# Re-pacing of the background weight-sum DMAs by weighted work instead of chunk index

A Trainium2 kernel in raw Bass, reviewed for correctness before it was run.

## The reference

~~~python
import jax, jax.numpy as jnp
from jax import lax
import numpy as np
D_MODEL = 1024
BATCH = 1
SEQ = 512
DEPTH = 2
CHUNK = 64
N_META = 16
EPS = 1e-6
GLA_HEADS = 4
GLA_DV = D_MODEL // 2 // GLA_HEADS
GLA_DK = GLA_DV // 2
GLA_LOWRANK = 16
GLA_TAU = 16.0
FOX_DH = 64
FOX_HEADS = D_MODEL // 2 // FOX_DH
Q_BLOCK = 128
FORGET_BIAS_INIT = 4.0
D_FF = 128 * (-(-8 * D_MODEL // (3 * 128)))
CONV_W = 3
GLA_WIDTH = GLA_HEADS * GLA_DV
FOX_WIDTH = FOX_HEADS * FOX_DH
MIX_WIDTH = GLA_WIDTH + FOX_WIDTH
IN_SIZES = (GLA_HEADS * GLA_DK, GLA_HEADS * GLA_DK, GLA_WIDTH, GLA_WIDTH, GLA_LOWRANK,
            FOX_WIDTH, FOX_WIDTH, FOX_WIDTH, FOX_HEADS)
N_IN = sum(IN_SIZES)
def rms_norm(x, g):
    xf = x.astype(jnp.float32)
    y = xf * lax.rsqrt(jnp.mean(xf * xf, axis=-1, keepdims=True) + EPS)
    return (y * g.astype(jnp.float32)).astype(x.dtype)
def chunk_kv_summary(k, v, log_a):
    log_b = jnp.cumsum(log_a, axis=3)
    log_end = log_b[:, :, :, -1:, :]
    u = jnp.einsum('bhntk,bhntv->bhnkv', k * jnp.exp(log_end - log_b), v)
    return u, jnp.exp(log_end[:, :, :, 0, :])
def gla_chunk_causal(q, k, v, log_a):
    B, L, H, _ = q.shape
    dv = v.shape[-1]
    n_chunks = (L - N_META) // CHUNK
    def split(t):
        t = jnp.transpose(t.astype(jnp.float32), (0, 2, 1, 3))
        d = t.shape[-1]
        return (t[:, :, :N_META].reshape(B, H, 1, N_META, d),
                t[:, :, N_META:].reshape(B, H, n_chunks, CHUNK, d))
    q_m, q_r = split(q)
    k_m, k_r = split(k)
    v_m, v_r = split(v)
    a_m, a_r = split(log_a)
    u_m, _ = chunk_kv_summary(k_m, v_m, a_m)
    s_meta = u_m[:, :, 0]
    u_r, decay_r = chunk_kv_summary(k_r, v_r, a_r)
    def step(s, inp):
        u_c, d_c = inp
        s = d_c[..., None] * s + u_c
        return s, s
    _, states = lax.scan(step, s_meta, (jnp.moveaxis(u_r, 2, 0), jnp.moveaxis(decay_r, 2, 0)))
    states = jnp.moveaxis(states, 0, 2)
    o_m = jnp.einsum('bhtk,bhkv->bhtv', q_m[:, :, 0], s_meta)
    o_r = jnp.einsum('bhntk,bhnkv->bhntv', q_r, states).reshape(B, H, n_chunks * CHUNK, dv)
    o = jnp.concatenate([o_m, o_r], axis=2)
    return jnp.transpose(o, (0, 2, 1, 3))
def forgetting_attention(q, k, v, log_f):
    B, L, H, dh = q.shape
    n_blk = -(-L // Q_BLOCK)
    pad = n_blk * Q_BLOCK - L
    c = jnp.cumsum(log_f.astype(jnp.float32), axis=1)
    c_k = jnp.transpose(c, (0, 2, 1))
    c_q = jnp.pad(c, ((0, 0), (0, pad), (0, 0)), mode='edge')
    q_pad = jnp.pad(q.astype(jnp.float32) * dh ** -0.5, ((0, 0), (0, pad), (0, 0), (0, 0)))
    q_blocks = jnp.moveaxis(q_pad.reshape(B, n_blk, Q_BLOCK, H, dh), 1, 0)
    c_blocks = jnp.moveaxis(jnp.transpose(c_q.reshape(B, n_blk, Q_BLOCK, H), (0, 1, 3, 2)), 1, 0)
    kf = k.astype(jnp.float32)
    vf = v.astype(jnp.float32)
    key_pos = jnp.arange(L)
    def block(inp):
        q_b, c_b, start = inp
        logits = (jnp.einsum('bqhd,bkhd->bhqk', q_b, kf)
                  + c_b[..., None] - c_k[:, :, None, :])
        q_pos = start + jnp.arange(Q_BLOCK)
        logits = jnp.where(key_pos[None, :] <= q_pos[:, None], logits, -jnp.inf)
        return jnp.einsum('bhqk,bkhd->bqhd', jax.nn.softmax(logits, axis=-1), vf)
    out = lax.map(block, (q_blocks, c_blocks, jnp.arange(n_blk) * Q_BLOCK))
    out = jnp.moveaxis(out, 0, 1).reshape(B, n_blk * Q_BLOCK, H, dh)
    return out[:, :L]
def conv_ffn(x, w_up, conv_w, conv_b, w_down):
    h = x @ w_up
    L = h.shape[1]
    hp = jnp.pad(h, ((0, 0), (CONV_W - 1, 0), (0, 0)))
    hc = conv_b
    for j in range(CONV_W):
        hc = hc + hp[:, j:j + L] * conv_w[j]
    u, g = jnp.split(hc, 2, axis=-1)
    return (jax.nn.silu(g) * u) @ w_down
def first_inputs(seed: int = 0) -> dict:
    key = jax.random.key(seed)
    ks = jax.random.split(key, 16)
    def nrm(k, shape, scale):
        return jax.random.normal(k, shape, jnp.float32) * scale
    return {
        'x': nrm(ks[0], (BATCH, SEQ, D_MODEL), 1.0),
        'meta_tokens': nrm(ks[1], (N_META, D_MODEL), 1.0),
        'attn_norm': 1.0 + nrm(ks[2], (DEPTH, D_MODEL), 0.02),
        'w_in': nrm(ks[3], (DEPTH, D_MODEL, N_IN), D_MODEL ** -0.5),
        'w_alpha_up': nrm(ks[4], (DEPTH, GLA_LOWRANK, GLA_HEADS * GLA_DK), GLA_LOWRANK ** -0.5),
        'b_alpha': nrm(ks[5], (DEPTH, GLA_HEADS * GLA_DK), 0.1),
        'b_forget': FORGET_BIAS_INIT + nrm(ks[6], (DEPTH, FOX_HEADS), 0.5),
        'gla_norm': 1.0 + nrm(ks[7], (DEPTH, GLA_WIDTH), 0.02),
        'fox_norm': 1.0 + nrm(ks[8], (DEPTH, FOX_WIDTH), 0.02),
        'w_out': nrm(ks[9], (DEPTH, MIX_WIDTH, D_MODEL), MIX_WIDTH ** -0.5),
        'ffn_norm': 1.0 + nrm(ks[10], (DEPTH, D_MODEL), 0.02),
        'w_up': nrm(ks[11], (DEPTH, D_MODEL, 2 * D_FF), D_MODEL ** -0.5),
        'conv_w': nrm(ks[12], (DEPTH, CONV_W, 2 * D_FF), CONV_W ** -0.5),
        'conv_b': nrm(ks[13], (DEPTH, 2 * D_FF), 0.02),
        'w_down': nrm(ks[14], (DEPTH, D_FF, D_MODEL), D_FF ** -0.5),
        'final_norm': 1.0 + nrm(ks[15], (D_MODEL,), 0.02),
    }
def first_block(x, meta_tokens, attn_norm, w_in, w_alpha_up, b_alpha, b_forget, gla_norm,
              fox_norm, w_out, ffn_norm, w_up, conv_w, conv_b, w_down, final_norm):
    B = x.shape[0]
    meta = jnp.broadcast_to(meta_tokens[None].astype(x.dtype), (B, N_META, D_MODEL))
    h = jnp.concatenate([meta, x], axis=1)
    L = h.shape[1]
    cuts = np.cumsum(IN_SIZES)[:-1].tolist()
    for i in range(DEPTH):
        xn = rms_norm(h, attn_norm[i])
        gq, gk, gv, gr, glr, fq, fk, fv, ff = jnp.split(xn @ w_in[i], cuts, axis=-1)
        log_a = jax.nn.log_sigmoid((glr @ w_alpha_up[i] + b_alpha[i]).astype(jnp.float32)) / GLA_TAU
        o_gla = gla_chunk_causal(gq.reshape(B, L, GLA_HEADS, GLA_DK) * GLA_DK ** -0.5,
                                 gk.reshape(B, L, GLA_HEADS, GLA_DK),
                                 gv.reshape(B, L, GLA_HEADS, GLA_DV),
                                 log_a.reshape(B, L, GLA_HEADS, GLA_DK)).astype(h.dtype)
        o_gla = rms_norm(o_gla, gla_norm[i].reshape(GLA_HEADS, GLA_DV)).reshape(B, L, GLA_WIDTH)
        o_gla = o_gla * jax.nn.silu(gr)
        log_f = jax.nn.log_sigmoid((ff + b_forget[i]).astype(jnp.float32))
        o_fox = forgetting_attention(fq.reshape(B, L, FOX_HEADS, FOX_DH),
                                     fk.reshape(B, L, FOX_HEADS, FOX_DH),
                                     fv.reshape(B, L, FOX_HEADS, FOX_DH), log_f).astype(h.dtype)
        o_fox = rms_norm(o_fox, fox_norm[i].reshape(FOX_HEADS, FOX_DH)).reshape(B, L, FOX_WIDTH)
        h = h + jnp.concatenate([o_gla, o_fox], axis=-1) @ w_out[i]
        h = h + conv_ffn(rms_norm(h, ffn_norm[i]), w_up[i], conv_w[i], conv_b[i], w_down[i])
    return rms_norm(h, final_norm)[:, N_META:]
DEPTH_2 = 1
N_HEADS = 8
HEAD_DIM = 128
ATTN_WIDTH = N_HEADS * HEAD_DIM
N_IDX_HEADS = 8
IDX_DIM = 64
TOPK_MAX = 256
CONV_WIDTH = D_MODEL
CONV_K = 3
D_FF_2 = ((8 * D_MODEL // 3 + 255) // 256) * 256
IDX_SCALE = (N_IDX_HEADS ** -0.5) * (IDX_DIM ** -0.5)
_PROJ_SIZES = [ATTN_WIDTH, ATTN_WIDTH, ATTN_WIDTH,
               N_IDX_HEADS * IDX_DIM, IDX_DIM, N_IDX_HEADS,
               CONV_WIDTH, CONV_WIDTH, CONV_WIDTH,
               D_MODEL, D_MODEL]
PROJ_WIDTH = int(sum(_PROJ_SIZES))
PROJ_SPLITS = [int(s) for s in np.cumsum(_PROJ_SIZES)[:-1]]
def rmsnorm(x, g):
    xf = x.astype(jnp.float32)
    y = xf * lax.rsqrt(jnp.mean(xf * xf, axis=-1, keepdims=True) + EPS)
    return (y * g.astype(jnp.float32)).astype(x.dtype)
def dsa_attention(q, k, v, q_idx, k_idx, w_idx):
    b, l = q.shape[0], q.shape[1]
    topk = min(TOPK_MAX, l // 4)
    n_blk = -(-l // Q_BLOCK)
    lp = n_blk * Q_BLOCK
    def pad(a):
        return jnp.pad(a, [(0, 0), (0, lp - l)] + [(0, 0)] * (a.ndim - 2))
    q, k, v, q_idx, k_idx, w_idx = (pad(a) for a in (q, k, v, q_idx, k_idx, w_idx))
    key_pos = jnp.arange(lp)
    def to_blocks(a):
        return jnp.moveaxis(a.reshape((b, n_blk, Q_BLOCK) + a.shape[2:]), 1, 0)
    def one_block(args):
        q_b, qi_b, w_b, start = args
        q_pos = start + jnp.arange(Q_BLOCK)
        visible = key_pos[None, :] <= q_pos[:, None]
        rel = jax.nn.relu(jnp.einsum('bthd,bsd->bths', qi_b, k_idx).astype(jnp.float32))
        score = jnp.einsum('bths,bth->bts', rel, w_b.astype(jnp.float32) * IDX_SCALE)
        score = jnp.where(visible[None], score, -jnp.inf)
        _, sel = lax.top_k(score, topk)
        k_sel = jax.vmap(lambda kb, ib: kb[ib])(k, sel)
        v_sel = jax.vmap(lambda vb, ib: vb[ib])(v, sel)
        valid = sel <= q_pos[None, :, None]
        logits = jnp.einsum('bthd,btkhd->bthk', q_b, k_sel).astype(jnp.float32) * (HEAD_DIM ** -0.5)
        logits = jnp.where(valid[:, :, None, :], logits, -jnp.inf)
        p = jax.nn.softmax(logits, axis=-1).astype(v_sel.dtype)
        return jnp.einsum('bthk,btkhd->bthd', p, v_sel)
    starts = jnp.arange(n_blk) * Q_BLOCK
    out = lax.map(one_block, (to_blocks(q), to_blocks(q_idx), to_blocks(w_idx), starts))
    out = jnp.moveaxis(out, 0, 1).reshape(b, lp, N_HEADS, HEAD_DIM)
    return out[:, :l]
def short_conv(u, w):
    return lax.conv_general_dilated(
        u, w[:, None, :].astype(u.dtype), window_strides=(1,), padding=[(CONV_K - 1, 0)],
        dimension_numbers=('NWC', 'WIO', 'NWC'), feature_group_count=u.shape[-1])
def second_inputs(seed: int = 0) -> dict:
    key = jax.random.key(seed)
    ks = jax.random.split(key, 16)
    f32 = jnp.float32
    nrm = lambda k, shape, scale: (jax.random.normal(k, shape, f32) * scale)
    gain = lambda k: 1.0 + 0.02 * jax.random.normal(k, (DEPTH_2, D_MODEL), f32)
    return {
        "x": nrm(ks[0], (BATCH, SEQ, D_MODEL), 1.0),
        "meta_tokens": nrm(ks[1], (N_META, D_MODEL), 1.0),
        "norm_mix_g": gain(ks[2]),
        "w_in": nrm(ks[3], (DEPTH_2, D_MODEL, PROJ_WIDTH), D_MODEL ** -0.5),
        "w_attn_out": nrm(ks[4], (DEPTH_2, ATTN_WIDTH, D_MODEL), ATTN_WIDTH ** -0.5),
        "conv_w": nrm(ks[5], (DEPTH_2, CONV_K, CONV_WIDTH), CONV_K ** -0.5),
        "w_conv_out": nrm(ks[6], (DEPTH_2, CONV_WIDTH, D_MODEL), CONV_WIDTH ** -0.5),
        "w_out": nrm(ks[7], (DEPTH_2, D_MODEL, D_MODEL), D_MODEL ** -0.5),
        "norm_ffn_g": gain(ks[8]),
        "w_gate": nrm(ks[9], (DEPTH_2, D_MODEL, D_FF_2), D_MODEL ** -0.5),
        "w_up": nrm(ks[10], (DEPTH_2, D_MODEL, D_FF_2), D_MODEL ** -0.5),
        "w_down": nrm(ks[11], (DEPTH_2, D_FF_2, D_MODEL), D_FF_2 ** -0.5),
        "norm_final_g": 1.0 + 0.02 * jax.random.normal(ks[12], (D_MODEL,), f32),
    }
def second_block(x, meta_tokens, norm_mix_g, w_in, w_attn_out, conv_w, w_conv_out, w_out,
              norm_ffn_g, w_gate, w_up, w_down, norm_final_g):
    b = x.shape[0]
    meta = jnp.broadcast_to(meta_tokens[None].astype(x.dtype), (b, N_META, x.shape[-1]))
    h = jnp.concatenate([meta, x], axis=1)
    l = h.shape[1]
    for i in range(DEPTH_2):
        a = rmsnorm(h, norm_mix_g[i])
        proj = a @ w_in[i]
        q, k, v, qi, ki, wi, cu, cb, cc, ga, gb = jnp.split(proj, PROJ_SPLITS, axis=-1)
        y_attn = dsa_attention(q.reshape(b, l, N_HEADS, HEAD_DIM),
                               k.reshape(b, l, N_HEADS, HEAD_DIM),
                               v.reshape(b, l, N_HEADS, HEAD_DIM),
                               qi.reshape(b, l, N_IDX_HEADS, IDX_DIM), ki, wi)
        y_attn = y_attn.reshape(b, l, ATTN_WIDTH) @ w_attn_out[i]
        y_conv = (cb * short_conv(cc * cu, conv_w[i])) @ w_conv_out[i]
        mixed = jax.nn.sigmoid(ga) * y_attn + jax.nn.sigmoid(gb) * y_conv
        h = h + mixed @ w_out[i]
        f = rmsnorm(h, norm_ffn_g[i])
        h = h + (jax.nn.silu(f @ w_gate[i]) * (f @ w_up[i])) @ w_down[i]
    out = rmsnorm(h, norm_final_g)
    return out[:, N_META:]
def setup_inputs(seed=0):
    out = dict(first_inputs(seed))
    for name, value in second_inputs(seed + 1).items():
        if name != "x":
            out[name + "_2"] = value
    return out
def reference(
    x, meta_tokens, attn_norm, w_in, w_alpha_up, b_alpha, b_forget, gla_norm, fox_norm, w_out,
    ffn_norm, w_up, conv_w, conv_b, w_down, final_norm, meta_tokens_2, norm_mix_g_2, w_in_2,
    w_attn_out_2, conv_w_2, w_conv_out_2, w_out_2, norm_ffn_g_2, w_gate_2, w_up_2, w_down_2,
    norm_final_g_2,
):
    x = first_block(
        x, meta_tokens, attn_norm, w_in, w_alpha_up, b_alpha, b_forget, gla_norm, fox_norm,
        w_out, ffn_norm, w_up, conv_w, conv_b, w_down, final_norm,
    )
    return second_block(
        x, meta_tokens_2, norm_mix_g_2, w_in_2, w_attn_out_2, conv_w_2, w_conv_out_2, w_out_2,
        norm_ffn_g_2, w_gate_2, w_up_2, w_down_2, norm_final_g_2,
    )
_drawn_inputs = setup_inputs
def setup_inputs(seed=0):
    import zlib
    import numpy as np
    out = dict(_drawn_inputs(seed))
    spreads = {}
    factors = {'gla_norm': 3.904, 'norm_mix_g_2': 2.725, 'norm_ffn_g_2': 11.273, 'norm_final_g_2': 8.027}
    for name, (base, spread) in spreads.items():
        noise = np.random.default_rng([zlib.crc32(name.encode()), seed]).standard_normal(out[name].shape)
        drawn = base * np.exp(spread * noise) if base else spread * noise
        out[name] = __import__('jax').numpy.asarray(drawn.astype(out[name].dtype))
    for name, factor in factors.items():
        out[name] = (out[name] * factor).astype(out[name].dtype)
    return out
~~~

## The kernel before

This version passed the check below.

Parts that the change does not touch are left out, as marked.

~~~python
from collections import deque
from contextlib import ExitStack
from itertools import zip_longest
import numpy as np
import concourse.bass as bass
from concourse import mybir
F32 = mybir.dt.float32
F32R = mybir.dt.float32r
BF16 = mybir.dt.bfloat16
ALU = mybir.AluOpType
ACT = mybir.ActivationFunctionType
AX = mybir.AxisListType
D = 1024
L = 528
NM = 16
EPS = 1e-6
BIG = 1e30
DFF = 2816
NFF = DFF // 128
TOK = [(0, 16), (16, 128), (144, 128), (272, 128), (400, 128)]
FULL = [(0, 0, 264), (1, 264, 264)]
REAL = [(0, 16, 512)]
TAPS = [(0, 12, 258), (1, 270, 258)]
HALVES = [(0, 272), (272, 256)]
NR = 4
NW = 2
WMAX = 11 * 128
QSCALE = 128 ** -0.5
IDX_SCALE = (8 ** -0.5) * (64 ** -0.5)
TOPK = 132
GATES = 3
WARM = 16
SEVEN = {0: 4, 1: 4, 2: 3}
STAGE = {0: (0, 264), 1: (12, 258), 2: (16, 256)}
SMALL = (0, 4, 5, 1, 6, 7, 2, 8, 9, 3, 10)
SUMS = (5, (1, 5)), (6, (5, 3)), (4, (6, 2)), (7, (5, 3))
EVERY = 5
RATE_STATE, RATE_OUT, RATE_FOX, RATE_INDEX, RATE_HEADS = 0.5, 0.75, 0.8, 0.33, 0.62
LNEXP = "natural_log_exp_and_others"
def by_seven(first):
    out, pairs = [], list(range(first, 11))
    if pairs:
        out += [(pairs[0], 1), (pairs[0], 2), (pairs[0], 5)]
    for n, jj in enumerate(pairs):
        if n + 2 < len(pairs):
            nx = pairs[n + 1]
            out += [(jj, 6), (nx, 1), (jj, 7), (nx, 2), (nx, 5), (jj, 3), (jj, 4)]
        elif n + 2 == len(pairs):
            nx = pairs[n + 1]
            out += [(jj, 6), (nx, 1), (jj, 7), (nx, 2), (nx, 5), (jj, 3), (nx, 6), (jj, 4), (nx, 7), (nx, 3), (nx, 4)]
    return out
def tiles():
    out = []
    def fm(role, name, layer, c0, nk=8, k0=0, cols=128):
        out.append(((name, layer, k0, nk, [(c0, cols)]), role))
    def tm(role, name, layer, c0, cols):
        step = 1024 // cols
        for k in range(0, 8, step):
            out.append(((name, layer, k, step, [(c0, cols)]), role + (k // step,)))
    def gated(f, half, u, g, pair, extra):
        name, layer, c0 = u
        plain = SEVEN[f] * (1 - half) if f in SEVEN else 11
        for jj in range(plain):
            fm(pair + (half, jj) + extra[0], name, layer, c0 + 128 * (11 * half + jj))
            fm(extra[2] + (half, jj) + extra[1], g[0], g[1], g[2] + 128 * (11 * half + jj))
        for jj, p in by_seven(plain):
            of, k0 = {1: (u, 0), 2: (u, 4), 5: (g, 0), 6: (g, 4), 7: (g, 0), 4: (u, 4), 3: (g, 4)}[p]
            fm(("seven", f, half, jj, p), of[0], of[1], of[2] + 128 * (11 * half + jj), nk=4, k0=k0)
    for l in range(2):
        gates = ("w_in", l, 0, 8, [(3088, 8), (1536, 16), (None, 8)]), ("ffglr", l)
        if l:
            out.append(gates)
        fm(("gq", l, 0), "w_in", l, 0)
        if not l:
            out.append(gates)
        fm(("gq", l, 1), "w_in", l, 128)
        tm(("gk", l), "w_in", l, 256, 256)
        tm(("gv", l), "w_in", l, 512, 512)
        tm(("fv", l), "w_in", l, 2576, 512)
        for p in range(4):
            if p >= 2:
                for h in (2 * p - 4, 2 * p - 3):
                    fm(("gr", l, h), "w_in", l, 1024 + 128 * h)
            fm(("fk", l, p), "w_in", l, 2064 + 128 * p)
            fm(("fq", l, p), "w_in", l, 1552 + 128 * p)
        for j in range(6):
            fm(("part", l, j), "w_out", l, 128 * j, nk=6)
        for j in range(6, 8):
            fm(("whole", l, j), "w_out", l, 128 * j)
        for j in range(6):
            fm(("out", l, j), "w_out", l, 128 * j, nk=2, k0=6)
        for half in range(2):
            gated(l, half, ("w_up", l, 0), ("w_up", l, DFF), ("up", l), ((0,), (1,), ("up", l)))
            for j in range(8):
                fm(("down", l, half, j), "w_down", l, 128 * j, nk=11, k0=11 * half)
    out.append((("w_in_2", 0, 0, 8, [(3584, 72)]), ("ki",)))
    for j in range(4):
        fm(("qi", j), "w_in_2", 0, 3072 + 128 * j)
    for j in range(8):
        fm(("cu", j), "w_in_2", 0, 3656 + 128 * j)
        fm(("cc", j), "w_in_2", 0, 5704 + 128 * j)
        fm(("cb", j), "w_in_2", 0, 4680 + 128 * j)
    tm(("vv", 0), "w_in_2", 0, 2048, 512)
    tm(("vv", 1), "w_in_2", 0, 2560, 512)
    for j in range(8):
        fm(("gb", j), "w_in_2", 0, 7752 + 128 * j)
        fm(("yc", j), "w_conv_out_2", 0, 128 * j)
    for h in range(8):
        fm(("dk", h), "w_in_2", 0, 1024 + 128 * h)
        fm(("dq", h), "w_in_2", 0, 128 * h)
        if h >= GATES:
            fm(("ga", h - GATES), "w_in_2", 0, 6728 + 128 * (h - GATES))
    for j in range(8 - GATES, 8):
        fm(("ga", j), "w_in_2", 0, 6728 + 128 * j)
    for j in range(8):
        fm(("ya", j), "w_attn_out_2", 0, 128 * j)
    for j in range(8):
        fm(("mo", j), "w_out_2", 0, 128 * j)
    for half in range(2):
        gated(2, half, ("w_up_2", 0, 0), ("w_gate_2", 0, 0), ("u2",), ((), (), ("g2",)))
        for j in range(8):
            fm(("d2", half, j), "w_down_2", 0, 128 * j, nk=11, k0=11 * half)
    return out
def chunk_plan():
    return ENTRIES
VEC = {}
def vec_plan():
    cols, at = [], 0
    def add(key, name, index, n):
        nonlocal at
        VEC[key] = at
        cols.append((name, index, n))
        at += -(-n // 128)
    for l in range(2):
        add(("attn", l), "attn_norm", (l,), 1024)
        add(("ffn", l), "ffn_norm", (l,), 1024)
        add(("gla", l), "gla_norm", (l,), 512)
        add(("fox", l), "fox_norm", (l,), 512)
        for t in range(3):
            add(("cw", l, t), "conv_w", (l, t), 2 * DFF)
        add(("cb", l), "conv_b", (l,), 2 * DFF)
        add(("bf", l), "b_forget", (l,), 8)
    add("final", "final_norm", (), 1024)
    add("mix2", "norm_mix_g_2", (0,), 1024)
    for t in range(3):
        add(("cw2", t), "conv_w_2", (0, t), 1024)
    add("ffn2", "norm_ffn_g_2", (0,), 1024)
    add("final2", "norm_final_g_2", (), 1024)
    return cols, at
PLAN = tiles()
ROLE = [role for _, role in PLAN]
SIZE = [nk * sum(n for _, n in cols) for (_, _, _, nk, cols), _ in PLAN]
WIDE = [sum(n for _, n in cols) for (_, _, _, _, cols), _ in PLAN]
AT = {role: i for i, role in enumerate(ROLE)}
TOKEN_MAJOR = ("gk", "gv", "fv", "vv")
PARTS = {"ki": FULL, "cu": TAPS, "cc": TAPS, "dk": FULL}
REALS = ("qi", "cb", "gb", "yc", "dq", "ga", "ya", "mo", "u2", "g2", "d2")
def parts_of(role):
    if role[0] in REALS or role[:2] == ("down", 1):
        return REAL
    if role[:2] == ("up", 1):
        return TAPS
    return PARTS.get(role[0], FULL)
def places():
    place, was, n = {}, {}, 0
    last, k = [-1] * (NW * WMAX), 0
    for i, role in enumerate(ROLE):
        if role[0] in ("out", "ffglr"):
            continue
        if role[0] == "seven":
            if ROLE[i - 1][0] != "seven":
                run = 1
                while ROLE[i + run][0] == "seven":
                    run += 1
                k = -run % 5
            at, k, n = 512 * k, (k + 1) % 5, n + n % 2
        else:
            at, n = WMAX * (n % NW), n + 1
        place[i] = at
        size = 512 if role[0] == "seven" else WMAX
        before = max(last[at:at + size])
        if before >= 0:
            was[i] = before
        last[at:at + size] = [i] * size
    return place, was
def raw_places():
    at, before, ring, count, n, k = {}, {}, {}, {}, 0, 0
    last, times = [-1] * (NR * WMAX), {}
    for i, role in enumerate(ROLE):
        if role[0] == "seven":
            if n % NR != NR - 1:
                n += NR - 1 - n % NR
            at[i], size, ring[i] = 512 * k, 512, SMALL[k]
            k = (k + 1) % 11
        else:
            at[i], size, ring[i] = WMAX * (n % NR), WMAX, n % NR
            n += 1
        times[ring[i]] = times.get(ring[i], 0) + 1
        count[i] = times[ring[i]]
        before[i] = max(last[at[i]:at[i] + size])
        last[at[i]:at[i] + size] = [i] * size
    return at, before, ring, count
def weight_places():
    entries, at, sums_at, made, ready, size, sums = [], {}, {}, [], {}, 0, 0
    for i, (entry, role) in enumerate(PLAN):
        if role[0] != "seven":
            at[i] = size
            entries.append(entry)
            size += 128 * SIZE[i]
        elif ROLE[i - 1][0] != "seven":
            f, half, first = role[1:4]
            pairs = range(first, 11)
            block = 65536 * len(pairs)
            blocks = {}
            for p in (1, 5, 2, 3):
                blocks[p] = size, False
                for jj in pairs:
                    entries.append(PLAN[AT["seven", f, half, jj, p]][0])
                    if p != 5:
                        at[AT["seven", f, half, jj, p]] = size
                    size += 65536
            own = blocks[5]
            for p, (base, more) in SUMS:
                base = own if p == 7 else blocks[base]
                more = own if p == 5 else blocks[more]
                made.append((sums, block, base, False))
                made.append((sums, block, more, True))
                blocks[p] = sums, True
                for jj in pairs:
                    c = AT["seven", f, half, jj, p]
                    at[c], ready[c] = sums, len(made)
                    sums += 65536
    return entries, at, made, ready, sums
PLACE, WAS = places()
RAWAT, RAWWAS, RING, LOADED = raw_places()
ENTRIES, WEIGHT_AT, MADE, READY, SUMS_SIZE = weight_places()
def schedule():
    steps = []
    state = {"split": 0, "next": 0, "spread": False, "made": 0}
    rests, held, todo = [], [], deque()
    done = set()
    def step(*what):
        steps.append(what)
    def background(i):
        if state["made"] < len(MADE) and i >= EVERY * state["made"] + 2:
            step("make", state["made"])
            state["made"] += 1
    def take():
        i = state["next"]
        state["next"] += 1
        background(i)
        drain()
        splits = []
        while state["split"] < len(PLAN):
            c = state["split"]
            if ROLE[c][0] == "out" or WAS.get(c, -1) >= i:
                break
            n = 2 if state["spread"] and SIZE[c] >= 768 else 1
            splits += [("split", c, q, n) for q in range(n)]
            state["split"] += 1
        later = [("rest", i, q) for i in rests for q in range(REST_PARTS.get(ROLE[i][0], 1))]
        rests.clear()
        if state["spread"]:
            for pair in zip_longest(later, splits):
                todo.extend(x for x in pair if x)
        else:
            todo.extend(splits + later)
            drain()
        return i
    def drip():
        if todo:
            what = todo.popleft()
            step(*what)
            if what[0] == "rest" and what[2] == REST_PARTS.get(ROLE[what[1]][0], 1) - 1:
                after_rest(what[1])
    def drain():
        while todo:
            drip()
    def flush():
        drain()
        todo.extend(("rest", i, q) for i in rests for q in range(REST_PARTS.get(ROLE[i][0], 1)))
        rests.clear()
        drain()
    def after_rest(i):
        role = ROLE[i]
        done.add(role)
        if role[0] == "down" and role[2] == 1:
            if role[1] == 0:
                prep(("attn", 1), role[3])
                step("xm", 1, role[3])
            else:
                step("prepmid", role[3])
        elif role[0] == "mo":
            prep(("ffn2",), role[1])
        elif role[0] == "d2" and role[1] == 1:
            step("sq", ("final",), role[2])
        elif role[0] == "gr":
            done.add(("mix", role[2]))
        elif role[0] == "qi":
            step("normed", 2 * role[1])
            step("normed", 2 * role[1] + 1)
    def prep(key, j):
        step("prep", key, j)
        step("sq", key, j)
    def let_go():
        for h in held:
            step("evac", h)
            done.add(("out of", ROLE[h]))
            rests.append(h)
        held.clear()
    def fm(hook=None, at=1, hold=False, before={}, early=()):
        i = take()
        for what in early:
            drip()
            step(*what)
        if early:
            let_go()
        nk = PLAN[i][0][3]
        for k in range(nk):
            if hook and k == at:
                step(*hook)
            if k in before:
                step(*before[k])
            step("mm", i, k, k + 1)
            if k < nk - 1:
                yield
        held.append(i)
        if not hold:
            let_go()
        yield
    def tm(hook=None):
        name = ROLE[state["next"]][0]
        n = 2 if name == "gk" else 4
        for c in range(n):
            i = take()
            for j in range(5):
                step("tm", i, j)
                if hook and c == j == 0:
                    step(*hook)
                    done.add(hook)
                if c == n - 1:
                    step("tmout", i, j)
                yield
        done.add(ROLE[i][:-1])
    def run(fg, bg=(), rate=lambda: 1.0):
        due, back, alive = 0.0, iter(bg), True
        for _ in fg:
            drip()
            due += rate()
            while alive and due >= 1.0:
                due -= 1.0
                try:
                    if next(back) == "blocked":
                        due = 0.0
                except StopIteration:
                    alive = False
        flush()
        for _ in back:
            pass
        state["spread"] = False
    pieces = deque()
    def seven():
        last = ()
        while ROLE[state["next"]][0] == "seven":
            i = state["next"]
            _, f, half, jj, p = ROLE[i]
            if ROLE[i - 1][0] != "seven":
                flush()
            state["next"] += 1
            background(i)
            while state["split"] < len(PLAN) and WAS.get(state["split"], -1) < i and ROLE[state["split"]][0] != "out":
                step("split", state["split"], 0, 1)
                state["split"] += 1
            if pieces:
                step(*pieces.popleft())
            if half == 0 and ROLE[i - 1][0] != "seven":
                last = deque(last_operands(f))
            if last:
                step(*last.popleft())
                step(*last.popleft())
            step("prod7", f, half, jj, p)
            step({1: "p1st", 2: "c11", 5: "p5th", 6: "u2nd", 7: "c22", 3: "c12", 4: "c21"}[p], f, half, jj)
            if p == 3 and f < 2:
                pieces.append(("conv7", f, half, jj, 1))
            if p == 4:
                pieces.extend([("conv7", f, half, jj, 0)] if f < 2 else [])
                pieces.extend(("%s7" % what, f, half, jj) for what in ("silu", "gate", "hidh", "hidl"))
            yield
        while pieces:
            step(*pieces.popleft())
        yield
    def operands(f):
        out = [("norm7", f, j) for j in range(8)] + [("high7", f, 1), ("low7", f, 1), ("high7", f, 2), ("low7", f, 2)]
        for p in 5, 6:
            out += [("sum7", f, p), ("high7", f, p), ("low7", f, p)]
        return out + [("sum7", f, 7), ("sum7", f, 3)]
    def last_operands(f):
        return [(kind, f, p) for p in (7, 3, 4) for kind in ("high7", "low7")]
    def short_split():
        assert ROLE[state["split"]][0] == "out"
        step("split", state["split"], 0, 1)
        state["split"] += 1
    def attention(l):
        step("zeros", l)
        state["spread"] = True
        whole = AT["whole", l, 6]
        late = []
        def fg():
            if l:
                first = take()
                step("ffp", l)
                step("ffc", l)
                yield from fm(hook=("rms", ("attn", l)), at=7, hold=True)
                held.clear()
                yield from fm(before={1: ("ffsel", l), 3: ("evac", first), 5: ("evac", first + 1)})
            else:
# ... lines 417 to 428 left out
            for role in ("gr", 0), ("gr", 1), ("fk", 2), ("fq", 2), ("gr", 2), ("gr", 3), ("fk", 3), ("fq", 3):
                assert ROLE[state["next"]] == (role[0], l, role[1])
                while role[0] == "fk" and ("pair", role[1] - 2) not in done:
                    yield
# ... lines 433 to 453 left out
            for k in range(7):
# ... lines 455 to 457 left out
                yield
            state["next"] += 1
            for k in range(7):
                step("mm", whole + 1, k, k + 1)
# ... lines 462 to 560 left out
        for j in range(6):
            i = state["next"]
            state["next"] += 1
            assert ROLE[i] == ("out", l, j)
            for k in range(2):
                step("mm", i, k, k + 1)
            if j in (0, 2):
                step("split", state["split"], 0, 1)
                state["split"] += 1
            step("evac", i)
            if j:
# ... lines 572 to 574 left out
    def ffn_conv(l):
        step("pads", l)
        def fg():
            for half in range(2):
                made = operands(l) if l in SEVEN and not half else []
                for jj in range(11 if l not in SEVEN else SEVEN[l] * (1 - half)):
                    first = half + jj == 0
                    now, made = ([], made) if first else (made[:8], made[8:])
                    yield from fm(hold=first, before={k: ("add", ("ffn", l), k) for k in range(1, 8)} if first else
                                  dict(enumerate(now[0:4], 2)))
                    yield from fm(hook=("rms", ("ffn", l)) if first else None, at=5, before=dict(enumerate(now[4:8], 2)))
                assert not made
                if l in SEVEN:
                    if l and not half:
                        step("meta2")
                    yield from seven()
                for _ in range(8):
                    yield from fm()
        run(fg())
    def index_and_conv():
        step("idxpads")
        state["spread"] = True
        def fg():
            yield from fm(hook=("rmsmid",), at=7, hold=True)
# ... lines 599 to 608 left out
            for _ in range(16):
                yield from fm()
        base = state["next"]
        def bg():
            while ("qi", 3) not in done or state["next"] < base + 6:
                yield "blocked"
            for i in range(4):
# ... lines 616 to 627 left out
    def heads():
        state["spread"] = True
        def fg():
            for h in range(8):
# ... lines 632 to 666 left out
    def ffn_gate():
        def fg():
            for half in range(2):
                made = operands(2) if 2 in SEVEN and not half else []
                for jj in range(11 if 2 not in SEVEN else SEVEN[2] * (1 - half)):
                    first = half + jj == 0
                    now, made = ([], made) if first else (made[:16], made[16:])
                    yield from fm(hold=first, before=dict(enumerate(now[0:8])))
                    yield from fm(hook=("rms", ("ffn2",)) if first else None, before=dict(enumerate(now[8:16])))
                assert not made
                if 2 in SEVEN:
                    yield from seven()
                for _ in range(8 - half):
                    yield from fm()
# ... lines 681 to 699 left out
    for j in range(8):
        step("prep", ("attn", 0), j)
        if j in (0, 3):
            step("split", 0, j // 3, 2)
        step("xm", 0, j)
    step("gains")
    step("split", 1, 0, 1)
    for j in range(8):
        step("sq", ("attn", 0), j)
        if j in (3, 5):
            step("split", 2, j // 4, 2)
        if j % 2:
            step("add", ("attn", 0), j // 2 + 1)
    for j in range(5, 8):
        step("add", ("attn", 0), j)
    state["split"] = 3
    for l in range(2):
        attention(l)
# ... lines 718 to 728 left out
BY_POOL = (2, 5)
REST_PARTS = {"gr": 3, "cc": 2, "cb": 2}
STEPS = schedule()
# ... lines 732 to 737 left out
NTH = ordinals()
# ... lines 739 to 746 left out
for _s in STEPS:
    if _s[0] == "split":
        SPLIT_DONE.setdefault(_s[1], []).append(NTH[_s])
        if ROLE[_s[1]][0] != "ffglr":
            _n += 1
            HIGH_DONE.setdefault(_s[1], []).append(_n)
LOAD_AT = {}
for _i in range(len(PLAN)):
    if RAWWAS[_i] >= 0:
        LOAD_AT.setdefault(RAWWAS[_i], []).append(_i)
OPERAND = count_of(("prep", "prepmid", "mixin", "attin"))
# ... lines 758 to 766 left out
SQ_ADD = square_adds()
def banks():
    out, g = {}, 0
    for i, role in enumerate(ROLE):
        if role[0] == "seven":
            first = AT[role[:4] + (1,)]
            if i == first:
# ... lines 774 to 784 left out
BANK = banks()
FIRST = {"ffglr", "ki"}
SUMS_DVE = count_of(("c11", "c22", "c12"))
SUMS_ACT = count_of(("p1st", "p5th", "u2nd", "c21"))
SUMS_IN = count_of(("norm7", "sum7"))
# ... lines 790 to 818 left out
class Signals:
    def __init__(self, nc, ctx):
        def new(name):
            return ctx.enter_context(nc.semaphore(name))
# ... lines 823 to 865 left out
        self.mixed, self.m_lo, self.final = new("mixed"), new("m_lo"), new("final")
        self.final_pool, self.made = new("final_pool"), new("made")
        self.consts, self.pool, self.sel, self.meta_pool = new("consts"), new("pool"), new("sel"), new("meta_pool")
        self.kzero, self.idxzero, self.vzero = new("kzero"), new("idxzero"), new("vzero")
class Memory:
    def __init__(self, nc, ctx, nvec):
        def sb(name, shape, dt=F32, c=ctx):
            return c.enter_context(nc.sbuf_tensor(name, shape, dt))
# ... lines 874 to 897 left out
        self.G = [ctx.enter_context(nc.psum_tensor(f"G{i}", [128, 2, 512], F32)) for i in range(2)]
        self.X = ctx.enter_context(nc.psum_tensor("X", [128, 4, 512], F32))
# ... lines 900 to 1025 left out
    def psum(self, i, rows=slice(0, 128)):
        parts, g = parts_of(ROLE[i]), self.pair(i)
        return g[rows, :, 0:parts[0][2]] if len(parts) == 2 else g[rows, 0, 0:parts[0][2]]
def split_view(ap, parts):
    return halves(ap) if len(parts) == 2 else ap
RMS = count_of(("rms", "rmsmid"))
RTOK = {("attn", 0): 1, ("attn", 1): 2, ("mid",): 3}
TM_LAST = [i for i, role in enumerate(ROLE) if role[0] in TOKEN_MAJOR and (i + 1 == len(PLAN) or ROLE[i + 1][:-1] != role[:-1])]
TM_CHUNK = {i: n + 1 for n, i in enumerate(i for i, role in enumerate(ROLE) if role[0] in TOKEN_MAJOR)}
TM_NTH = {ROLE[i][:-1]: n + 1 for n, i in enumerate(TM_LAST)}
def pe_program(nc, m, s):
    e = nc.tensor
    X = m.X
# ... lines 1039 to 1075 left out
    def wait_weights(i, k):
        nk, n = PLAN[i][0][3], len(SPLIT_DONE[i])
        if k % (nk // n if n > 1 else nk) == 0:
            e.wait_ge(s.w_lo, SPLIT_DONE[i][k * n // nk])
    def mm(i, ka, kb):
# ... lines 1081 to 1084 left out
        M = min(w, 128)
# ... lines 1086 to 1112 left out
    def prod7(f, half, jj, p):
        i, key = AT["seven", f, half, jj, p], (f, half, jj)
        g, n = BANK[i], STAGE[f][1]
        out = X[:, 2 + g, 0:n] if p == 2 else m.G[g][:, 1 if p in (5, 3) else 0, 0:n]
# ... lines 1117 to 1260 left out
    BLOCKS = ((0,), (1, 2), (3, 4))
# ... lines 1262 to 1330 left out
    def fs(l, w):
# ... lines 1332 to 1354 left out
        for at, mt in diagonal:
            for hh in range(2):
                done = e.matmul(X[:, hh, at:at + mt], m.identb[:, :], m.trib[:, 0:mt], start=False, stop=True,
                                skip_group_check=True)
                if (at, mt) == diagonal[-1]:
# ... lines 1360 to 1375 left out
    def fo(l, w):
# ... lines 1377 to 1390 left out
        for q, (j, t, at, nq, first, last) in enumerate(tiles):
            for hh in range(2):
                c = 128 * p + 64 * hh
                done = e.matmul(X[64 * hh:64 * hh + 64, 3, at:at + nq], m.fv[:, j, c:c + 64],
                                m.PT[:, 2 * (n % 2) + hh, t, 0:nq], start=first, stop=last)
                if q == len(tiles) - 1:
                    done.then_inc(s.fo, 1)
    def nsum(l, p, q):
# ... lines 1399 to 1480 left out
def act_program(nc, m, s, XT):
    e = nc.scalar
    X = m.X
    own = Tally(s.act)
    table = {"set": None}
    BLOCKS = ((0,), (1, 2), (3, 4))
    def lnexp():
        if table["set"] != "lnexp":
            e.preload_act_table_set(LNEXP)
            table["set"] = "lnexp"
    def split(i, q, parts):
        c = slice(q * SIZE[i] // parts, (q + 1) * SIZE[i] // parts)
        if ROLE[i][0] == "ffglr":
# ... lines 1494 to 1503 left out
    def prep(key, j):
# ... lines 1505 to 1516 left out
        t0 = NM if key == ("ffn2",) else 0
        operand_high(m.aH[:, j, t0:L], m.hT[:, j, t0:L], m.vc(key if len(key) == 2 else "ffn2", j))
    def sq(key, j):
        t0 = NM if key in (("ffn2",), ("final",)) else 0
# ... lines 1521 to 1717 left out
    def high7(f, p):
        e.wait_ge(s.seven_in, SUMS_IN["norm7", f, 7] if p in (1, 2, 4) else SUMS_IN["sum7", f, p])
        if p in (7, 3, 4):
            e.wait_ge(s.chunk, AT["seven", f, 0, SEVEN[f], 1])
        e.activation(m.seven_operand(f, p)[0], m.seven_source(f, p), ACT.Copy).then_inc(s.seven_hi, 1)
    def p1st(f, half, jj):
        i, n, nth = AT["seven", f, half, jj, 1], STAGE[f][1], nth7(f, half, jj)
        e.wait_ge(s.chunk, i + 1)
        if f == 2:
# ... lines 1727 to 1731 left out
    def p5th(f, half, jj):
        i, n, nth = AT["seven", f, half, jj, 5], STAGE[f][1], nth7(f, half, jj)
        e.wait_ge(s.chunk, i + 1)
        if f == 2 and nth >= 2:
            e.wait_ge(s.hid_lo, nth - 1)
        e.activation(m.pair_out(f, jj, 1)[:, n:2 * n], m.G[BANK[i]][:, 1, 0:n], ACT.Copy).then_inc(s.sums_act, 1)
    def u2nd(f, half, jj):
        i, n = AT["seven", f, half, jj, 6], STAGE[f][1]
        e.wait_ge(s.chunk, i + 1)
        e.activation(m.pair_out(f, jj, 1)[:, 0:n], m.G[BANK[i]][:, 0, 0:n], ACT.Copy).then_inc(s.sums_act, 1)
    def c21(f, half, jj):
        i, n = AT["seven", f, half, jj, 4], STAGE[f][1]
        e.wait_ge(s.chunk, i + 1)
        e.activation(m.pair_out(f, jj, 0)[:, n:2 * n], m.G[BANK[i]][:, 0, 0:n], ACT.Copy).then_inc(s.sums_act, 1)
# ... lines 1746 to 1800 left out
    def gz(l, bk):
        n = 3 * l + bk + 1
        js = BLOCKS[bk]
        mt, w = TOK[js[0]][1], 256 * len(js)
        tv = m.S[0:mt, 0:6, :, :].rearrange("p a b c -> p (a b c)")[:, 512 * bk:512 * bk + w]
        e.wait_ge(s.gz, n)
# ... lines 1807 to 1812 left out
    def gb(l, bk):
        n = 3 * l + bk + 1
        js = BLOCKS[bk]
        mt, w = TOK[js[0]][1], 256 * len(js)
        tv = m.S[0:mt, 0:6, :, :].rearrange("p a b c -> p (a b c)")[:, 512 * bk:512 * bk + w]
        e.wait_ge(s.gb, n)
# ... lines 1819 to 1917 left out
    lnexp()
    parts = {"high7": high7, "p1st": p1st, "p5th": p5th, "u2nd": u2nd, "c21": c21, "conv7": conv7, "silu7": silu7, "hidh7": hidh7, "split": split, "prep": prep, "xm": xm, "gains": gains, "ffc": ffc, "sq": sq, "rms": rms, "prepmid": prepmid, "last": last, "rmshalf": rmshalf, "rmsmid": rmsmid, "rmsend": rmsend, "midln": midln, "midexp": midexp,
             "tmout": tmout, "rest": rest, "evac": evac, "mixin": mixin, "attin": attin, "gz": gz, "gb": gb, "gdec": gdec,
             "go": go, "gn": gn, "fsum": fsum, "ft": ft, "fs": fs, "fo": fo, "nsq": nsq, "nsum": nsum, "is": iscore, "dt": dt,
# ... lines 1922 to 1939 left out
def dve_program(nc, m, s):
    e = nc.vector
    X = m.X
    own = Tally(s.dve)
    BLOCKS = ((0,), (1, 2), (3, 4))
    def split(i, q, parts):
        c = slice(q * SIZE[i] // parts, (q + 1) * SIZE[i] // parts)
        if ROLE[i][0] == "ffglr":
# ... lines 1948 to 1970 left out
    def prep(key, j):
        if key == ("attn", 0) and j == 0:
            e.wait_ge(s.inputs, 32)
        t0 = NM if key == ("ffn2",) else 0
        operand_low(("prep", key, j), m.aL[:, j, t0:L], m.hT[:, j, t0:L], m.vc(key if len(key) == 2 else "ffn2", j),
                    m.aH[:, j, t0:L])
    def prepmid(j):
# ... lines 1978 to 2266 left out
    def c11(f, half, jj):
        i, n = AT["seven", f, half, jj, 2], STAGE[f][1]
        out = m.pair_out(f, jj, 0)[:, 0:n]
        e.wait_ge(s.sums_act, SUMS_ACT["p1st", f, half, jj])
        e.wait_ge(s.chunk, i + 1)
        e.tensor_tensor(out, out, X[:, 2 + BANK[i], 0:n], ALU.add).then_inc(s.sums_dve, 1)
    def c22(f, half, jj):
        i, n = AT["seven", f, half, jj, 7], STAGE[f][1]
        out = m.pair_out(f, jj, 1)[:, n:2 * n]
        e.wait_ge(s.sums_act, SUMS_ACT["p5th", f, half, jj])
        e.wait_ge(s.chunk, i + 1)
        e.tensor_tensor(out, out, m.G[BANK[i]][:, 0, 0:n], ALU.add).then_inc(s.sums_dve, 1)
    def c12(f, half, jj):
        i, n = AT["seven", f, half, jj, 3], STAGE[f][1]
        out = m.pair_out(f, jj, 1)[:, 0:n]
        e.wait_ge(s.sums_act, SUMS_ACT["u2nd", f, half, jj])
# ... lines 2283 to 2312 left out
    def last(half):
        i = len(PLAN) - 1
        c = slice(NM + 256 * half, NM + 256 * half + 256)
        e.wait_ge(s.chunk, i + 1 + half)
# ... lines 2317 to 2332 left out
    def gz(l, bk):
        n = 3 * l + bk + 1
        js = BLOCKS[bk]
        mt, w = TOK[js[0]][1], 256 * len(js)
        tv = m.S[0:mt, 0:6, :, :].rearrange("p a b c -> p (a b c)")[:, 512 * bk:512 * bk + w]
        e.wait_ge(s.gz_ln, n)
        e.scalar_tensor_tensor(out=flat(m.la[0:mt, js[0]:js[0] + len(js), :]), in0=X[0:mt, bk, 0:w], scalar=0.0, in1=tv,
                               op0=ALU.min, op1=ALU.subtract).then_inc(s.la, 1)
    def gb(l, bk):
        n = 3 * l + bk + 1
        js = BLOCKS[bk]
        mt, w = TOK[js[0]][1], 256 * len(js)
        tv = m.S[0:mt, 0:6, :, :].rearrange("p a b c -> p (a b c)")[:, 512 * bk:512 * bk + w]
        kv = flat(m.gk[0:mt, js[0]:js[0] + len(js), :])
        e.wait_ge(s.gb_exp, n)
        if bk == 0:
# ... lines 2349 to 2499 left out
    parts = {"norm7": norm7, "sum7": sum7, "low7": low7, "c11": c11, "c22": c22, "c12": c12, "conv7": conv7, "gate7": gate7,
             "hidl7": hidl7, "split": split, "gains": gains, "prep": prep, "prepmid": prepmid, "mixin": mixin, "attin": attin, "sq": sq, "add": add,
             "rmsmid": rmsmid, "midln": midln, "rtok": rtok, "tmout": tmout, "evac": evac, "rest": rest, "normed": normed, "last": last, "store": store,
             "pads": pads, "gz": gz, "gb": gb, "gst": gst, "gn": gn, "fsum": fsum, "fs": fs, "fmeta": fmeta, "fn": fn, "ftail": ftail,
# ... lines 2504 to 2507 left out
def pool_program(nc, m, s, CS, W, SU):
# ... lines 2509 to 2544 left out
    def zeros(l):
# ... lines 2546 to 2550 left out
        before[:] = [s.kzero, l + 1]
    def make(n):
        to, size, (at, of_sums), add = MADE[n]
        out = SU[to:to + size].rearrange("(p n) -> p n", p=128)
        block = (SU if of_sums else W)[at:at + size].rearrange("(p n) -> p n", p=128)
        if n:
            e.wait_ge(s.made, 16 * n)
        if add:
            e.dma_start(out, block, accum_op=ALU.add, max_dma_last_dim=8192).then_inc(s.made, 16)
        else:
            e.dma_start(out, block).then_inc(s.made, 16)
    def fsum(l):
        ordered()
# ... lines 2564 to 2611 left out
    for t in range(4):
        for c, n, row in (0, 8, 0), (32, 16, 8):
# ... lines 2614 to 2619 left out
            else:
                done.then_inc(*own.one())
                before[:] = [own.sem, own.n]
    parts = {"make": make, "xm": xm, "store": store, "zeros": zeros, "fsum": fsum, "sums": sums, "idxpads": idxpads, "rtok": rtok}
    for kind, *args in STEPS:
        if kind in parts:
            parts[kind](*args)
def sp_program(nc, m, s, W, XT, MT, VE, WAU, OUT, SU):
    e = nc.sync
    def load(i):
# ... lines 2630 to 2634 left out
        if i in READY:
            e.wait_ge(s.made, 16 * READY[i])
        src = (SU if i in READY else W)[WEIGHT_AT[i]:WEIGHT_AT[i] + 128 * SIZE[i]]
        e.dma_start(m.raw(i), src.rearrange("(p n) -> p n", p=128)).then_inc(s.ring[RING[i]], 16)
    def split(i, q, parts):
        if q == parts - 1:
            for c in LOAD_AT.get(i, ()):
# ... lines 2642 to 2664 left out
    e.dma_start(m.wau[32:49, :, :], WAU.rearrange("l r n -> r l n")).then_inc(s.alpha, 16)
    parts = {"split": split, "meta2": meta2, "store": store}
    for kind, *args in STEPS:
        if kind in parts:
            parts[kind](*args)
    e.wait_ge(s.out, 256)
def program(nc, W, XT, MT, VE, WAU, CS, OUT):
    vec_plan()
    with ExitStack() as ctx:
        s = Signals(nc, ctx)
        m = Memory(nc, ctx, VE.shape[1])
        SU = nc.dram_tensor("weight_sums", (SUMS_SIZE,), F32, kind="Internal").ap()
# ... lines 2677 to 2716 left out
def kernel(**inputs):
    import concourse.bacc as bacc
    from concourse.bass_utils import run_bass_kernel_spmd
    nc = bacc.Bacc("TRN2", target_bir_lowering=False, num_devices=1)
    arrays = layouts(inputs)
    aps = [nc.dram_tensor(n, a.shape, mybir.dt.from_np(a.dtype), kind="ExternalInput").ap()
           for n, a in arrays.items()]
    out = nc.dram_tensor("out_t", (D, 512), F32, kind="ExternalOutput").ap()
    sums = nc.dram_tensor("sums", (2, 8, L), F32, kind="Internal").ap()
# ... lines 2726 to 2729 left out
~~~

## The change

The Strassen-style FFN stages need sums of weight blocks, which the Pool queue builds in DRAM with 48 copy and accumulate DMAs ("make" steps). The change places these steps by an estimate of work done, where a small seven-product chunk counts a quarter of a full chunk. The first 16, which the first layer needs soon, come every 3.5 units. The other 32 are spread at 8 units each over the rest of the kernel, so that they compete less with weight loads.

~~~diff
--- before.py
+++ after.py
@@ -33,9 +33,9 @@
 SEVEN = {0: 4, 1: 4, 2: 3}
 STAGE = {0: (0, 264), 1: (12, 258), 2: (16, 256)}
 SMALL = (0, 4, 5, 1, 6, 7, 2, 8, 9, 3, 10)
 SUMS = (5, (1, 5)), (6, (5, 3)), (4, (6, 2)), (7, (5, 3))
-EVERY = 5
+EVERY = 3.5, 8
 RATE_STATE, RATE_OUT, RATE_FOX, RATE_INDEX, RATE_HEADS = 0.5, 0.75, 0.8, 0.33, 0.62
 LNEXP = "natural_log_exp_and_others"
 def by_seven(first):
     out, pairs = [], list(range(first, 11))
@@ -235,16 +235,18 @@
 RAWAT, RAWWAS, RING, LOADED = raw_places()
 ENTRIES, WEIGHT_AT, MADE, READY, SUMS_SIZE = weight_places()
 def schedule():
     steps = []
-    state = {"split": 0, "next": 0, "spread": False, "made": 0}
+    state = {"split": 0, "next": 0, "spread": False, "made": 0, "work": 0}
     rests, held, todo = [], [], deque()
     done = set()
     def step(*what):
         steps.append(what)
     def background(i):
-        if state["made"] < len(MADE) and i >= EVERY * state["made"] + 2:
-            step("make", state["made"])
+        n = state["made"]
+        state["work"] += 0.25 if ROLE[i][0] == "seven" else 1
+        if n < len(MADE) and state["work"] >= (2 + EVERY[0] * n if n < 16 else 2 + EVERY[0] * 16 + EVERY[1] * (n - 16)):
+            step("make", n)
             state["made"] += 1
     def take():
         i = state["next"]
         state["next"] += 1
~~~

## The check

The check is the build for the chip, then a run in the instruction-level simulator with its race detector on. The run must end, and the outputs must be finite and agree with the reference within bounds. The ways it can end:

A. it passes
B. a data race: two accesses to the same memory (SBUF, PSUM or DRAM) that nothing orders, a PSUM bank conflict among them
C. a semaphore race: a wait that different increments can meet, or an increment or clear that is not ordered with a wait and can change what the wait sees
D. deadlock or hang: instructions wait on each other for ever, whether the build finds the cycle, the simulator stops, or the run times out
E. NaN or inf turns up in an output or on the way
F. wrong values: finite, but they differ from the reference by more than the check allows
G. a read of memory that was never written or still holds another tile's data, or an access out of bounds
H. the build refuses the kernel: no space, an operand or instruction that the hardware rules do not allow, or a check of the builder such as low-precision accumulation
I. the chip stops the program with an error

## The review, before the run

The arithmetic inside each engine is untouched. Only the position of the `make` steps in `STEPS` moves, so the risk lies in the order of Pool's stream against SP's.

**Data and semaphores of `make`.** Each DMA follows `e.wait_ge(s.made, 16 * n)`, so makes are strictly serial. A sum that reads an earlier sum, or accumulates onto a copy, is therefore ordered. SP reads `SU` only after `e.wait_ge(s.made, 16 * READY[i])`. With serial makes, that value means the first READY makes have landed. No race and no unwritten read arise, and values are unchanged.

**Whether all makes are emitted.** There are six (f, half) blocks of 8 makes, so 48. Make 47 needs work 58 + 8·31 = 306. Total work is roughly 310 to 323, so it is emitted during or just after the last sevens. No Pool step except the final `store` is likely near it, so Pool reaches it early.

**Deadlines.** Pool does not follow PE. A make waits only for the previous make, so Pool runs ahead until its next other step (`xm`, `zeros`, `fsum`, `sums`, `idxpads`, `rtok`, `store`). A late make is harmless unless such a step stands before it and depends on the waiting load.

- f0 half 0 (makes 0–7): make 7 is at work 26.5, before the loads issued around chunks 42–45. Safe.
- f0 half 1 (makes 8–15): make 15 is at 54.5, about when chunk 99 is taken. The next Pool step comes no earlier than the later downs. Safe.
- f1 half 0 (makes 16–23): make 23 is at 114, in layer 1 attention or its ups. The Pool steps before it depend on nothing later than layer 1 attention. Safe.
- f1 half 1 (makes 24–31): doubtful, worked out below.

**f1 half 1 in numbers.** The plan puts its sevens at chunks 293–369. Chunk 298 is `("seven", 1, 1, 0, 7)`, whose READY is 32. Its raw slot k = 4 lies in ring 1, so its load goes out at the split of chunk 291, around the take of 290.

Each layer has 63 full chunks and 126 sevens. The six `out` chunks and `whole + 1` advance `state["next"]` without `background`. Work is then at most 56 + 31.5 = 87.5 after layer 0 and at most 145.75 at chunk 290. Only makes 0–26 precede that load in step order.

Work at chunk 377, the end of layer 1, is at most 175. Make 30 needs 170, but make 31 needs 58 + 8·15 = 178. Make 31 is therefore emitted after `step("idxpads")`, which opens `index_and_conv`, and at the earliest in the take of chunk 380.

Before the change, make 31 came at i ≥ 157, far ahead of both. Now Pool must finish `idxpads` before it issues make 31, while SP sits at `made >= 512` for chunk 298 with every later load behind it. PE then stops at chunk 298, inside the layer 1 FFN.

If `idxpads` waits for a buffer that the FFN still uses, the cycle closes: Pool waits for the FFN, the FFN for the load, the load for make 31, and make 31 for Pool. The body of `idxpads` is left out. It stands at the opening of a new phase, and `zeros(l)` is likewise repeated for each layer. Both suggest memory shared with the FFN, and so a wait for its end. An `rtok` for the mid norm placed before chunk 380 would block in the same way. If the pads have memory of their own, Pool passes and the kernel works.

**Other items.** PSUM banks, shapes, dtypes, rings and `LOADED` counts come from `PLAN`, which does not change. `background` emits at most one make per call, and the thresholds are at least 3.5 apart, so none pile up.

**Least trusted place:** make 31 behind `idxpads` in Pool's in-order stream.

Chances: A 0.24, B 0.01, C 0.005, D 0.72, E 0.005, F 0.005, G 0.005, H 0.005, I 0.005.

Forecast: D

## The result

The version deadlocked.

~~~text
DeadlockException: Deadlock detected!
simulate(): machine quiescent with 6 timeline(s) still parked — deadlock:
  core 0 I-19616: parked on SemWait { wait: SyncWait { sync_type: semaphore, id: 106, ant_name: Some("ring6"), wait_mode: sem_ge_imm, wait_value: Some(272), wait_reg: None }, receive_overhead_ns: 4 }
  core 0 I-24523: parked on SemWait { wait: SyncWait { sync_type: semaphore, id: 151, ant_name: Some("w_hi"), wait_mode: sem_ge_imm, wait_value: Some(360), wait_reg: None }, receive_overhead_ns: 7 }
  core 0 I-24525: parked on DeviceAcquire { device: Engine { engine: DVE, component: WAIT_STAGE }, role: OTHER, parts: DeviceParts { mask: 65535, mode: 0 } }
  core 0 I-27385: parked on SemWait { wait: SyncWait { sync_type: semaphore, id: 129, ant_name: Some("chunk"), wait_mode: sem_ge_imm, wait_value: Some(378), wait_reg: None }, receive_overhead_ns: 8 }
  core 0 I-28184: parked on SemWait { wait: SyncWait { sync_type: semaphore, id: 245, ant_name: Some("made"), wait_mode: sem_ge_imm, wait_value: Some(512), wait_reg: None }, receive_overhead_ns: 0 }
  core 0 I-9350: parked on SemWait { wait: SyncWait { sync_type: semaphore, id: 183, ant_name: Some("sums_act"), wait_mode: sem_ge_imm, wait_value: Some(103), wait_reg: None }, receive_overhead_ns: 12 }
  Core 0: PE waits for ACT, ACT waits for SP, SP waits for PL, PL waits for PE.
  Core 0: PE is stuck at I-9350 (EventSemaphore, just before kernel.py:1143): sums_act (Sem183) is 101 and must be >= 103. ACT I-19622 (Activation, kernel.py:1739) would add 1, but comes 4 instructions after I-19616, where ACT is stuck; 118 more instructions would add to it.
  Core 0: ACT is stuck at I-19616 (EventSemaphore, just before kernel.py:1503): ring6 (Sem106) is 256 and must be >= 272. SP I-28184 (DMACopy, kernel.py:2640) would add 16, but SP is stuck at it; 18 more instructions would add to it.
  Core 0: SP is stuck at I-28184 (DMACopy, kernel.py:2640): made (Sem245) is 496 and must be >= 512. PL I-27394 (DMACopy, kernel.py:2561) would add 16, but comes 5 instructions after I-27385, where PL is stuck; 16 more instructions would add to it.
  Core 0: PL is stuck at I-27385 (EventSemaphore, just before kernel.py:2519): chunk (Sem129) is 298 and must be >= 378. PE I-9362 (Matmult, kernel.py:1143) would add 1, but comes 12 instructions after I-9350, where PE is stuck; 328 more instructions would add to it.
[cut]
~~~

## The repair

A later version passed the same check. Against the failing version:

~~~diff
--- before.py
+++ after.py
@@ -28,19 +28,19 @@
 QSCALE = 128 ** -0.5
 IDX_SCALE = (8 ** -0.5) * (64 ** -0.5)
 TOPK = 132
 GATES = 3
 WARM = 16
 SEVEN = {0: 4, 1: 4, 2: 3}
 STAGE = {0: (0, 264), 1: (12, 258), 2: (16, 256)}
 SMALL = (0, 4, 5, 1, 6, 7, 2, 8, 9, 3, 10)
 SUMS = (5, (1, 5)), (6, (5, 3)), (4, (6, 2)), (7, (5, 3))
-EVERY = 3.5, 8
+EVERY = 3.5, 5
 RATE_STATE, RATE_OUT, RATE_FOX, RATE_INDEX, RATE_HEADS = 0.5, 0.75, 0.8, 0.33, 0.62
 LNEXP = "natural_log_exp_and_others"
 def by_seven(first):
     out, pairs = [], list(range(first, 11))
     if pairs:
         out += [(pairs[0], 1), (pairs[0], 2), (pairs[0], 5)]
     for n, jj in enumerate(pairs):
         if n + 2 < len(pairs):
             nx = pairs[n + 1]
~~~

## Why

**Fault.** The new pacing places make 31 in Pool's stream behind a Pool step that waits for the end of the layer 1 FFN. That FFN needs make 31.

The lines are `EVERY = 3.5, 8` and the threshold `2 + EVERY[0] * 16 + EVERY[1] * (n - 16)`. For n = 31 this is 2 + 56 + 8·15 = 178 units of work. Each layer has 63 full chunks and 126 sevens. The six `out` chunks and `whole + 1` never reach `background`, so a layer adds at most 56 + 31.5 = 87.5. Layer 1 ends, at chunk 377, with at most 175. Make 30 needs 170 and falls inside layer 1. Make 31 cannot be emitted before the take of chunk 380, after `step("idxpads")` has opened `index_and_conv`. Under `EVERY = 5` it came at i ≥ 157.

**Code order, by engine.**

- SP: the sevens of f1 half 1 are chunks 293–369. Chunk 298 is `("seven", 1, 1, 0, 7)`, with READY 32. Its raw slot is k = 4, and `SMALL[4]` is ring 6. Its load follows the split of chunk 291.
- ACT: the split of 298 stands before `p5th` of pair 0, which stands before `u2nd` of pair 0.
- PE: `prod7` of chunk 298 comes after that of chunk 296, whose output `u2nd` empties from the same half of `m.G`.
- Pool: a wait for chunk ≥ 378 stands before make 31.

**Who waits for whom.**

- SP is parked on `made` ≥ 512 = 16·32 and sees 496 = 16·31, so makes 0–30 have landed. The missing one is make 31, an accumulate.
- ACT is parked on ring6 ≥ 272. Slot k = 4 had 12 loads in layer 0 and 4 in f1 half 0, so the 17th load of the ring is chunk 298's.
- PE is parked on sums_act ≥ 103. The 25 earlier pairs gave 100, and `p1st` of this pair made it 101. `p5th` would make it 102 and `u2nd` 103.
- Pool is parked on chunk ≥ 378, meaning chunks 0–377 complete. PE has completed 298 of them, which are 0–297.

The cycle is PE → ACT → SP → Pool → PE. DVE's wait on `w_hi` is not on it.

**Repair.** The single changed line, `EVERY = 3.5, 5`, lowers make 31 to 2 + 56 + 5·15 = 133. If every chunk but those seven per layer reaches `background`, which the left-out lines do not let a reader confirm, work is 127.5 when the sevens of f1 half 0 begin and 139.75 when they end. Make 31 is then emitted among those sevens, ahead of chunk 298's load and of every step of `index_and_conv`.

This cures the cycle rather than hiding it, because Pool no longer has to pass the layer's end before issuing that DMA. The cure rests on a constant, however. `background` does not look at `READY`, so nothing in it places a make ahead of the load that waits for it. The quarter weight for sevens and the first pace of 3.5 remain in the passing version, so neither alone is the fault.

**Not settled.** Pool's wait is reported just before kernel.py:2519. The change adds two lines, so this is line 2517 of the printed numbering, inside a left-out part. `idxpads` is the visible candidate, but its body is not shown, nor which memory the wait protects. Whether makes 32–47 at the pace of 8 would have blocked later is not run.

## On a chip

The kernel would hang on a chip as well. Each engine follows its own in-order stream, the four waits form a closed ring, and nothing outside it raises the missing semaphores, so timing cannot break it. This rests on the code and the tool's cycle; the Trainium skill, "Debugging Trainium Hangs", names an unsatisfiable set of semaphore waits as a cause of kernel hangs.

## The review in hindsight

The review was right, and the deciding step was comparing two positions in step order: "Make 31 is therefore emitted after `step("idxpads")`" against chunk 298's load at the split of chunk 291. It gave the waiting value `made >= 512`, the stopped chunk and the direction of the cycle, and the tool confirmed all three. Its guess that the Pool step waits for the FFN's end was marked as doubtful and matches chunk ≥ 378.

One detail was wrong: "Its raw slot k = 4 lies in ring 1". Slot 4's bytes do fall inside full slot 1, which is why chunk 291 is the earlier owner, but the semaphore is `SMALL[4]`, ring 6, as the tool shows. The forecast did not depend on it.

The review also did not trace how PE stops. PE is parked on `sums_act`, because ACT's split of 298 stands ahead of the evacuations PE needs. Counting four ACT sums per pair would have given 103.

## What to carry to other kernels

When a change re-paces background work on an in-order queue, compute for each item where it is emitted and where its result is first needed. Then list the other steps of that queue between the two points. An item may be emitted after its consumer without harm only if no step ahead of it on its own queue waits, directly or through other engines, for that consumer. Repeat the arithmetic for the last item of every group, since a pace that suits the first items can push a later one past a phase boundary.
